# A change to a kernel

A Trainium2 kernel in raw Bass for eight cores. Each change is traced through the code before it is run; then its result is given, and at the end why.

## The inputs

From the reference program:

~~~python
D_MODEL = 1024
BATCH = 8
SEQ = 2048
DEPTH = 1
DEC_BATCH = 128
DEC_SEQ = 4
PAST_LEN = 16384
N_META = 16
MIX_WIDTH = D_MODEL
C_CONV = MIX_WIDTH // 2
C_POOL = MIX_WIDTH - C_CONV
CONV_WIDTH = 31
CONV_HIST = CONV_WIDTH - 1
POOL_WINDOWS = (2, 4, 8, 16)
N_POOL_GROUPS = len(POOL_WINDOWS)
POOL_GROUP = C_POOL // N_POOL_GROUPS
POOL_HIST = max(POOL_WINDOWS) - 1
D_IN = 2 * C_CONV + C_POOL
D_FF = ((8 * D_MODEL // 3 + 127) // 128) * 128
EPS = 1e-6
def setup_inputs(seed: int = 0) -> dict:
    key = jax.random.key(seed)
    ks = jax.random.split(key, 24)
    n = jax.random.normal
    f = jnp.float32
    def gain(k, shape):
        return 1.0 + 0.05 * n(k, shape, f)
    return {
        "x_prompt": n(ks[0], (BATCH, SEQ, D_MODEL), f),
        "x_sample": n(ks[1], (DEC_BATCH, DEC_SEQ, D_MODEL), f),
        "state_conv": 0.5 * n(ks[2], (DEPTH, DEC_BATCH, CONV_HIST, C_CONV), f),
        "state_pool": n(ks[3], (DEPTH, DEC_BATCH, POOL_HIST, C_POOL), f),
        "meta_tokens": n(ks[4], (N_META, D_MODEL), f),
        "norm_ffn1": gain(ks[5], (DEPTH, D_MODEL)),
        "w_ffn1_gate": n(ks[6], (DEPTH, D_MODEL, D_FF), f) * D_MODEL ** -0.5,
        "w_ffn1_up": n(ks[7], (DEPTH, D_MODEL, D_FF), f) * D_MODEL ** -0.5,
        "w_ffn1_down": n(ks[8], (DEPTH, D_FF, D_MODEL), f) * D_FF ** -0.5,
        "norm_mix": gain(ks[9], (DEPTH, D_MODEL)),
        "w_in": n(ks[10], (DEPTH, D_MODEL, D_IN), f) * D_MODEL ** -0.5,
        "b_in": 0.02 * n(ks[11], (DEPTH, D_IN), f),
        "w_dw": n(ks[12], (DEPTH, CONV_WIDTH, C_CONV), f) * CONV_WIDTH ** -0.5,
        "b_dw": 0.02 * n(ks[13], (DEPTH, C_CONV), f),
        "ln_conv_g": gain(ks[14], (DEPTH, C_CONV)),
        "ln_conv_b": 0.02 * n(ks[15], (DEPTH, C_CONV), f),
        "w_pool": n(ks[16], (DEPTH, N_POOL_GROUPS, POOL_GROUP, POOL_GROUP), f) * POOL_GROUP ** -0.5,
        "pool_scale": gain(ks[17], (DEPTH, C_POOL)),
        "w_out": n(ks[18], (DEPTH, MIX_WIDTH, D_MODEL), f) * MIX_WIDTH ** -0.5,
        "b_out": 0.02 * n(ks[19], (DEPTH, D_MODEL), f),
        "norm_ffn2": gain(ks[20], (DEPTH, D_MODEL)),
        "w_ffn2_gate": n(ks[21], (DEPTH, D_MODEL, D_FF), f) * D_MODEL ** -0.5,
        "w_ffn2_up": n(ks[22], (DEPTH, D_MODEL, D_FF), f) * D_MODEL ** -0.5,
        "w_ffn2_down": n(ks[23], (DEPTH, D_FF, D_MODEL), f) * D_FF ** -0.5,
        "norm_final": gain(jax.random.fold_in(key, 99), (D_MODEL,)),
    }
~~~

## The kernel

This version passes the check below. Parts that the changes do not touch are left out, as marked.

~~~python
import numpy as np
import concourse.bass as bass
import concourse.mybir as mybir
from contextlib import ExitStack
from concourse.bass_utils import run_bass_kernel_spmd
F32 = mybir.dt.float32
BF16 = mybir.dt.bfloat16
AF = mybir.ActivationFunctionType
ALU = mybir.AluOpType
D = 1024
KC = 8
DFF = 2816
JC = 22
CC = 512
NMETA = 16
SEQ = 2048
PT = NMETA + SEQ
NSS = 16
DSEQ = 4
ST = NSS * DSEQ
T = PT + ST
CONV_W = 31
CH = 30
PH = 15
PX = 16
WINS = (2, 4, 8, 16)
EPS = 1e-6
COL0 = (0, 1024)
NG = (1024, 1104)
NP = (1024, 1040)
TILES = (((0, 512), (512, 512)), ((0, 368), (368, 368), (736, 368)))
BLOCKS = (tuple(range(0, 8)), tuple(range(8, 17)))
NB = 17
C_BIN, C_BDW, C_LNG, C_LNB, C_PSC, C_WDW = 0, 12, 16, 20, 24, 28
NCONST = C_WDW + CONV_W * 4
NW = 12
WSLOT = 2048
DSL = 11
OSL = 4
NSTG = 5
NBO = 4
NXN = 3
NSG = 4
HMAX = 1104
CV = (1, 2)
LN_AT = (4, 3)
class Signal:
    def __init__(self, es, nc, name, events, step=1):
        self.s = es.enter_context(nc.semaphore(name))
        self.step = step
        self.value = {e: (i + 1) * step for i, e in enumerate(events)}
    def at(self, event):
        return self.value[event]
    def total(self):
        return len(self.value) * self.step
def rows_of(b):
    return min(128, T - b * 128)
def group_of(b):
    return 0 if b < 8 else 1
def local(b):
    return b * 128 - COL0[group_of(b)]
# ... lines 62 to 77 left out
def blocks_in(G, t):
    c, n = TILES[G][t]
    return [b for b in BLOCKS[G] if local(b) < c + n and local(b) + rows_of(b) > c]
def halves(G):
    b0, b1 = BLOCKS[G][-2:]
    return [(b, i) for b in BLOCKS[G][:-2] for i in range(2)] + [(b0, 0), (b1, 0), (b0, 1), (b1, 1)]
def gu_order(f, G):
    nt = len(TILES[G])
    if (f, G) != (0, 1):
        return [(j, t) for t in range(nt) for j in (0, 1)] + [(j, t) for j in range(2, JC) for t in range(nt)]
    return [(j, t) for j in range(JC) for t in range(nt)]
def gu_units(f, G, js):
    return [(f"f{f}", G, j, t) for j, t in gu_order(f, G) if j in js]
def z_units(G):
    if G == 0:
        return [("z", 0, c, t) for c in range(6) for t in range(2)]
    first = [("z", 1, c, t) for c in (0, 1) for t in (0, 1)] + [("z", 1, c, 2) for c in (0, 1)]
    return first + [("z", 1, c, t) for c in range(2, 6) for t in range(3)]
ALLJ = tuple(range(JC))
UNITS = (gu_units(0, 0, ALLJ) + gu_units(0, 1, (0,)) + z_units(0) + gu_units(0, 1, ALLJ[1:]) + z_units(1)
         + gu_units(1, 0, ALLJ) + gu_units(1, 1, ALLJ))
UNIT_NO = {u: n for n, u in enumerate(UNITS)}
def down_seq(f, G):
    return [("d", f, b, i) for b, i in halves(G)]
def ln_group(f, G):
    return {(0, 1): 0, (1, 0): 1}.get((f, G))
def cv_seq(G):
    return [("c", G, c, t) for c in range(4) for t in range(len(TILES[G]))]
def q_seq(G):
    return [("q", G, t, g) for t in range(len(TILES[G])) for g in range(4)]
DSEQ_PE = (down_seq(0, 0) + cv_seq(0) + q_seq(0) + down_seq(0, 1) + cv_seq(1) + [("o", b, h) for b in BLOCKS[0] for h in range(2)]
           + q_seq(1) + down_seq(1, 0) + [("o", b, h) for b in BLOCKS[1] for h in range(2)] + down_seq(1, 1))
DNO = {x: n for n, x in enumerate(DSEQ_PE)}
AFTER_LN = (z_units(1)[0:2], gu_units(1, 1, ALLJ)[0:2])
WEIGHTS = ([("gu", 0, 0, j) for j in ALLJ] + [("wd", 0, 0, k) for k in range(DSL)]
           + [("gu", 0, 1, 0)] + [("win", 0, c) for c in range(6)] + [("dg", 0, i) for i in range(CV[0])]
           + [("gu", 0, 1, j) for j in ALLJ[1:]] + [("wd", 0, 1, k) for k in range(DSL)]
           + [("win", 1, c) for c in range(6)] + [("dg", 1, i) for i in range(CV[1])] + [("wout", 0, k) for k in range(OSL)] + [("gu", 1, 0, j) for j in ALLJ] + [("wd", 1, 0, k) for k in range(DSL)]
           + [("wout", 1, k) for k in range(OSL)] + [("gu", 1, 1, j) for j in ALLJ] + [("wd", 1, 1, k) for k in range(DSL)])
WNO = {w: n for n, w in enumerate(WEIGHTS)}
VISITS = ([("n1", b) for b in range(NB)] + [("d1", b) for b in range(NB)] + [("out", b) for b in BLOCKS[0]]
          + [("d2", b) for b in BLOCKS[0]] + [("out", b) for b in BLOCKS[1]] + [("d2", b) for b in BLOCKS[1]])
VNO = {v: n for n, v in enumerate(VISITS)}
NORMED = [v for v in VISITS if v[0] != "d2"]
XNO = {v: n for n, v in enumerate(NORMED)}
KIND = {"n1": 0, "d1": 1, "out": 2}
POOLED = PX + HMAX
NPS = NSS * (PH + DSEQ)
def sg_users():
    users = []
    first = {}
    for u in UNITS:
        first[u] = len(users)
        if u[0] != "z":
            users.append(u)
        elif u[2] < 4:
            users += [u, u]
    return users, first
SG_USERS, SG_FIRST = sg_users()
def build_program():
    nc = bass.Bass("TRN2", target_bir_lowering=False)
    def din(name, shape):
        return nc.dram_tensor(name, list(shape), F32, kind="ExternalInput").ap()
    def dout(name, shape):
        return nc.dram_tensor(name, list(shape), F32, kind="ExternalOutput").ap()
# ... lines 143 to 150 left out
    wd = [din("wd1", (DSL, 128, WSLOT)), din("wd2", (DSL, 128, WSLOT))]
    win = din("win", (6, 128, WSLOT))
    wout = din("wout", (OSL, 128, WSLOT))
# ... lines 154 to 167 left out
    xr = nc.dram_tensor("xr", [T, D], F32).ap()
    es = ExitStack()
    def sb(name, shape, dt=F32):
        return es.enter_context(nc.sbuf_tensor("sb_" + name, list(shape), dt))
    def pst(name, shape, dt=F32):
        return es.enter_context(nc.psum_tensor(name, list(shape), dt))
    with es:
        ring = [sb(f"w{i}", (128, WSLOT), BF16) for i in range(NW)]
        hbuf = sb("h", (128, JC * HMAX), BF16)
        xT_t = [sb("xa", (128, KC * NG[0]), BF16), sb("xb", (128, KC * NG[1]), BF16)]
        stg = [sb(f"stg{i}", (128, D)) for i in range(NSTG)]
        xn_t = [sb(f"xn{i}", (128, D), BF16) for i in range(NXN)]
# ... lines 180 to 190 left out
        ident = sb("ident", (128, 128), BF16)
# ... lines 192 to 207 left out
        psd = [pst(f"psd{i}", (128, 512)) for i in range(2)]
        pst_t = [pst(f"pst{i}", (128, KC, 128), BF16) for i in range(2)]
        h = hbuf[:, :].rearrange("p (j n) -> p j n", n=HMAX)
        xT = [xT_t[G][:, :].rearrange("p (k n) -> p k n", n=NG[G]) for G in range(2)]
# ... lines 212 to 219 left out
        ssums_t = [h32[:, o + i * NPS:o + (i + 1) * NPS] for i in range(2)]
        o += 2 * NPS
        sacc = h32[:, o:o + 4 * ST].rearrange("p (c n) -> p c n", n=ST)
        assert o + 4 * ST <= JC * HMAX // 2
        psext = psx[:, :, PX:].rearrange("p g (s n) -> p g s n", n=PH + DSEQ)
        cnv = [xT[G][:, 0:KC:2, :] for G in range(2)]
        cbf_t += [sg_t[0][:, 0:256].bitcast(BF16), sg_t[0][:, 256:512].bitcast(BF16)]
        csq_t += [sg_t[2][:, 0:256].bitcast(BF16), sg_t[2][:, 256:512].bitcast(BF16)]
        ln_rstd, ln_mr = sg_t[1], sg_t[3]
        def cc(col):
            return consts[:, col:col + 1]
        def seqs(x):
            return x.rearrange("p (s i) -> p s i", i=DSEQ)
        def gu_w(n, a, kc):
            return ring[n % NW][:, (a * KC + kc) * 128:(a * KC + kc + 1) * 128]
        def flat_w(n0, flat):
            return ring[(n0 + flat // 4) % NW][:, flat % 4 * 512:(flat % 4 + 1) * 512]
        def w_src(n):
            w = WEIGHTS[n]
            if w[0] == "gu":
                return wgu[w[1]][w[3], :, :]
            if w[0] == "wd":
                return wd[w[1]][w[3], :, :]
            return {"win": win, "wout": wout, "dg": wdiag}[w[0]][w[2], :, :]
        def sig(name, events, step=1):
            return Signal(es, nc, name, events, step)
        d_const = sig("d_const", ["ident", "consts"], 16)
        d_invc = sig("d_invc", ["invc", "psext"], 16)
        d_cast = sig("d_cast", ["usext", "wpool"], 16)
        d_gb1 = sig("d_gb1", ["g1", "g2"], 16)
        d_gb2 = sig("d_gb2", ["gm", "gf"], 16)
        d_bo = [sig(f"d_bo{i}", range(i, NB, NBO), 16) for i in range(NBO)]
        d_w = [sig(f"d_w{i}", [n for n in range(len(WEIGHTS)) if n % NW == i], 16) for i in range(NW)]
        def pieces(v):
            return segments(v[1]) if v[0] in ("n1", "d1") else [("r", v[1] * 128, 0, rows_of(v[1]))]
        def out_pieces(v):
            if v[0] == "n1":
                return []
            if v[0] == "d2":
                return [x for x in segments(v[1]) if x[0] != "meta"]
            return [("r", v[1] * 128, 0, rows_of(v[1]))]
# ... lines 261 to 263 left out
        d_old = sig("d_old", range(2), 16)
        d_new = sig("d_new", ["ncp", "npp", "ncs", "nps"], 16)
        pe_g = sig("pe_g", UNITS)
        pe_u = sig("pe_u", UNITS)
        pe_d = sig("pe_d", DSEQ_PE)
        pe_wd = sig("pe_wd", [("wd", 0, 0, k) for k in range(DSL - 1)] + [("wd", 0, 1, k) for k in range(DSL - 1)]
                    + [("wout", 0, k) for k in (0, 2)] + [("wd", 1, 0, k) for k in range(DSL - 1)] + [("wout", 1, k) for k in (0, 2)]
                    + [("wd", 1, 1, k) for k in range(DSL - 1)])
        pe_t = sig("pe_t", NORMED)
        ln_steps = [(G, t, c) for G in range(2) for t in range(len(TILES[G])) for c in range(4)]
        ln_tiles = [(G, t) for G in range(2) for t in range(len(TILES[G]))]
        pe_ln = sig("pe_ln", ln_tiles)
        a_g = sig("a_g", UNITS)
# ... lines 277 to 279 left out
        a_t = sig("a_t", NORMED)
# ... lines 281 to 292 left out
        for f, G in ((0, 0), (0, 1), (2, 0), (1, 0), (2, 1), (1, 1)):
# ... lines 294 to 306 left out
        def weight_landed(n):
            return d_w[n % NW].s, d_w[n % NW].at(n)
        def weight_used(n):
# ... lines 310 to 314 left out
            if w[0] == "dg":
                return pe_d.s, pe_d.at(cv_seq(w[1])[-1])
            if w in pe_wd.value:
                return pe_wd.s, pe_wd.at(w)
            if w[0] == "wd":
                return pe_d.s, pe_d.at(("d", w[1], BLOCKS[w[2]][-1], 1))
            return pe_d.s, pe_d.at(("o", BLOCKS[w[1]][-1], w[2] // 2))
        def x_landed(v):
            x = d_x[VNO[v] % NSTG]
            return x.s, x.at((v, len(pieces(v)) - 1))
        def stored(v):
            x = d_st[VNO[v] % NSTG]
            return x.s, x.at((v, len(out_pieces(v)) - 1))
        def stage(v):
            return stg[VNO[v] % NSTG]
        def store(e, v):
            for k, (kind, r0, p0, nr) in enumerate(out_pieces(v)):
                dst = {"p": yp, "s": ys, "r": xr}[kind]
                e.dma_start(out=dst[r0:r0 + nr, :], in_=stage(v)[p0:p0 + nr, :]).then_inc(d_st[VNO[v] % NSTG].s, 16)
        def norm_kind(f):
            return "n1" if f == "f0" else "out"
        block = es.enter_context(nc.Block())
        @block.tensor
        def _(e):
            def free_pair(u):
                n = UNIT_NO[u]
                if n < 2:
                    return None, None
                was = UNITS[n - 2]
                if was[0] == "z":
                    return (a_g.s, a_g.at(was)), (a_b.s, a_b.at(was))
                return (a_g.s, a_g.at(was)), (v_un.s, v_un.at(was))
            def unit(u, w):
# ... lines 348 to 351 left out
                if j == 0:
                    k = "d1" if kind == "z" else norm_kind(kind)
                    e.wait_ge(a_t.s, a_t.at((k, blocks_in(G, t)[-1])))
                e.wait_ge(*weight_landed(n))
                for g in range(2):
# ... lines 357 to 361 left out
                for kc in range(KC):
                    ins = e.matmul(psg[pair][:, 0:N], lhsT=gu_w(n, 0, kc), rhs=xT[G][:, kc, c0:c0 + N], start=(kc == 0), stop=(kc == KC - 1))
                ins.then_inc(pe_g.s, 1)
                if free_u:
                    e.wait_ge(*free_u)
# ... lines 367 to 369 left out
            def gate_up(f, G, j, t):
                unit((f"f{f}", G, j, t), ("gu", f, G, j))
            def free_d(x):
                n = DNO[x]
                if n >= 2:
                    was = DSEQ_PE[n - 2]
                    if was[0] == "d":
                        e.wait_ge(v_x.s, v_x.at(((f"d{was[1] + 1}", was[2]), was[3])))
                    elif was[0] == "o":
                        e.wait_ge(v_x.s, v_x.at((("out", was[1]), was[2])))
                    elif was[0] == "q":
                        e.wait_ge(a_q.s, a_q.at(was))
                    else:
                        e.wait_ge(a_cv.s, a_cv.at(was))
            def down(f, b, half):
                G = group_of(b)
# ... lines 386 to 391 left out
                for j in range(JC):
# ... lines 393 to 395 left out
                    if b == BLOCKS[G][0] and flat % 4 == 0:
                        e.wait_ge(*weight_landed(n0 + flat // 4))
                    ins = e.matmul(psd[DNO[x] % 2][0:rows, :], lhsT=h[:, j, c0:c0 + rows], rhs=flat_w(n0, flat), start=(j == 0), stop=(j == JC - 1))
                    if b == BLOCKS[G][-1] and flat % 4 == 3 and flat // 4 < DSL - 1:
                        ins.then_inc(pe_wd.s, 1)
                ins.then_inc(pe_d.s, 1)
            def conv(G):
                n0 = WNO["dg", G, 0]
                for i in range(CV[G]):
                    e.wait_ge(*weight_landed(n0 + i))
                e.wait_ge(v_un.s, v_un.at(("z", G, 3, len(TILES[G]) - 1)))
                if G == 1:
                    e.wait_ge(v_hist.s, v_hist.at(3))
                for c in range(4):
                    for t, (c0, N) in enumerate(TILES[G]):
                        x = ("c", G, c, t)
                        Np = min(N, NP[G] - c0)
                        bank = psd[DNO[x] % 2]
                        free_d(x)
                        for k in range(4 * CV[G]):
                            w = ring[(n0 + k // 4) % NW][:, (k % 4 * 4 + c) * 128:(k % 4 * 4 + c + 1) * 128]
                            ins = e.matmul(bank[:, 0:Np], lhsT=w, rhs=ubuf[:, c, c0 + k:c0 + k + Np], start=(k == 0), stop=(k == 4 * CV[G] - 1))
                        ins.then_inc(pe_d.s, 1)
            def out(b):
                G = group_of(b)
                rows = rows_of(b)
                c0 = local(b)
                n0 = WNO["wout", G, 0]
                if b == BLOCKS[G][0]:
                    e.wait_ge(a_q.s, a_q.at(q_seq(G)[-1]))
                t_of = [t for t, (tc, n) in enumerate(TILES[G]) if tc < c0 + rows][-1]
                e.wait_ge(a_c.s, a_c.at((G, t_of, 3)))
                for half in range(2):
                    x = ("o", b, half)
                    free_d(x)
                    for k in range(KC):
                        flat = half * KC + k
                        if b == BLOCKS[G][0] and flat % 4 == 0:
                            e.wait_ge(*weight_landed(n0 + flat // 4))
                        lhs = cnv[G][:, k, c0:c0 + rows] if k < 4 else qbuf[:, k - 4, c0:c0 + rows]
                        ins = e.matmul(psd[DNO[x] % 2][0:rows, :], lhsT=lhs, rhs=flat_w(n0, flat), start=(k == 0), stop=(k == KC - 1))
                        if b == BLOCKS[G][-1] and k == 3:
                            ins.then_inc(pe_wd.s, 1)
                    ins.then_inc(pe_d.s, 1)
            def transpose(v):
                n = XNO[v]
                rows = rows_of(v[1])
                e.wait_ge(v_xn.s, v_xn.at(v))
                if n >= 2:
                    e.wait_ge(a_t.s, a_t.at(NORMED[n - 2]))
                for kc in range(KC):
                    ins = e.transpose(out=pst_t[n % 2][:, kc, 0:rows], in_=xn_t[n % NXN][0:rows, kc * 128:(kc + 1) * 128], identity=ident[0:rows, 0:rows])
                ins.then_inc(pe_t.s, 1)
            def q(G, t, g):
                x = ("q", G, t, g)
                c0, N = TILES[G][t]
                free_d(x)
                e.wait_ge(v_dd.s, v_dd.at((G, g)))
                e.matmul(psd[DNO[x] % 2][:, 0:N], lhsT=wpool_b[:, g, :], rhs=qbuf[:, g, c0:c0 + N], start=True, stop=True).then_inc(pe_d.s, 1)
            def ln_stats(G, t):
                N = TILES[G][t][1]
                if t == 0:
                    e.wait_ge(v_un.s, v_un.at(gu_units(G, 1 - G, ALLJ)[-1]))
                elif t >= 2:
                    e.wait_ge(v_ln.s, v_ln.at((G, t - 2, 2)))
                for c in range(4):
                    e.wait_ge(a_cs.s, a_cs.at((G, t, c)))
                    e.matmul(psg[t % 2][:, 0:N], lhsT=ones_ln[:, :], rhs=cbf_t[c][:, 0:N], start=(c == 0), stop=(c == 3), skip_group_check=True)
                    ins = e.matmul(psu[t % 2][:, 0:N], lhsT=ones_ln[:, :], rhs=csq_t[c][:, 0:N], start=(c == 0), stop=(c == 3), skip_group_check=True)
                ins.then_inc(pe_ln.s, 1)
            def down_phase(f, G):
                g = ln_group(f, G)
                done = []
                for b, half in halves(G):
# ... lines 470 to 476 left out
                    if g is not None and 0 <= t < len(TILES[g]):
                        ln_stats(g, t)
            e.wait_ge(v_const.s, v_const.total())
            for b in range(4):
                transpose(("n1", b))
# ... lines 482 to 529 left out
        def _(e):
            def sg_free(u, i):
                k = SG_FIRST[u] + i
                if k >= NSG:
                    e.wait_ge(v_un.s, v_un.at(SG_USERS[k - NSG]))
                return sg_t[k % NSG]
            def silu(f, G, j, t):
                u = (f"f{f}", G, j, t)
                N = TILES[G][t][1]
                dst = sg_free(u, 0)
                e.wait_ge(pe_g.s, pe_g.at(u))
                e.activation(out=dst[:, 0:N], in_=psg[UNIT_NO[u] % 2][:, 0:N], func=AF.Silu).then_inc(a_g.s, 1)
            def z(G, c, t):
                u = ("z", G, c, t)
                c0, N = TILES[G][t]
                pair = UNIT_NO[u] % 2
                if c < 4:
                    th, ah = sg_free(u, 0), sg_free(u, 1)
                    e.wait_ge(pe_g.s, pe_g.at(u))
                    e.activation(out=ah[:, 0:N], in_=psg[pair][:, 0:N], func=AF.Identity, bias=hb[:, c:c + 1], scale=0.5).then_inc(a_g.s, 1)
                    e.wait_ge(pe_u.s, pe_u.at(u))
                    e.activation(out=th[:, 0:N], in_=psu[pair][:, 0:N], func=AF.Tanh, bias=hb[:, 4 + c:5 + c], scale=0.5).then_inc(a_b.s, 1)
                    return
                Np = min(N, NP[G] - c0)
                for i, (bank, ready, done) in enumerate(((psg, pe_g, a_g), (psu, pe_u, a_b))):
# ... lines 555 to 557 left out
                    if N > Np:
                        ins = e.activation(out=psext[:, g, :, PH:PH + DSEQ], in_=seqs(bank[pair][:, Np:N]), func=AF.Identity, bias=cc(C_BIN + 8 + g))
                    ins.then_inc(done.s, 1)
            def deviation(v):
                n = VNO[v]
                rows = rows_of(v[1])
                if v[0] == "n1":
                    e.wait_ge(*x_landed(v))
                else:
                    e.wait_ge(v_x.s, v_x.at((v, 1)))
                    if v[0] != "d2":
                        store(e, v)
                junk = xn_t[XNO[v] % NXN] if v in XNO else xn_t[n % NXN]
                if v in XNO and XNO[v] >= NXN:
                    e.wait_ge(pe_t.s, pe_t.at(NORMED[XNO[v] - NXN]))
                e.activation(out=junk[0:rows, :], in_=stage(v)[0:rows, :], func=AF.Square, accum_out=ss[0:rows, n:n + 1]).then_inc(a_ss.s, 1)
                e.wait_ge(a_ss.s, a_ss.at(v))
                e.activation(out=sd[0:rows, n:n + 1], in_=ss[0:rows, n:n + 1], func=AF.Sqrt, scale=1.0 / D, bias=epsc[0:rows, 0:1]).then_inc(a_sd.s, 1)
            def evacuate(v):
                b = v[1]
                rows = rows_of(b)
                e.wait_ge(pe_t.s, pe_t.at(v))
                e.activation(out=xT[group_of(b)][:, :, local(b):local(b) + rows], in_=pst_t[XNO[v] % 2][:, :, 0:rows], func=AF.Copy).then_inc(a_t.s, 1)
            def q(G, t, g):
                x = ("q", G, t, g)
                c0, N = TILES[G][t]
                e.wait_ge(pe_d.s, pe_d.at(x))
                e.activation(out=qbuf[:, g, c0:c0 + N], in_=psd[DNO[x] % 2][:, 0:N], func=AF.Identity, scale=cc(C_PSC + g)).then_inc(a_q.s, 1)
            def conv(G):
                for c in range(4):
                    for t, (c0, N) in enumerate(TILES[G]):
                        x = ("c", G, c, t)
                        Np = min(N, NP[G] - c0)
                        e.wait_ge(pe_d.s, pe_d.at(x))
                        e.activation(out=c32[G][:, c, c0:c0 + Np], in_=psd[DNO[x] % 2][:, 0:Np], func=AF.Identity, bias=cc(C_BDW + c)).then_inc(a_cv.s, 1)
            def ln_copies(G, t):
                c0, N = TILES[G][t]
                if t:
                    e.wait_ge(pe_ln.s, pe_ln.at((G, t - 1)))
                else:
                    e.wait_ge(v_un.s, v_un.at(gu_units(G, 1 - G, ALLJ)[-1]))
                for c in range(4):
                    e.wait_ge(v_cv.s, v_cv.at((G, c, CONV_W - 1)))
                    e.activation(out=cbf_t[c][:, 0:N], in_=c32[G][:, c, c0:c0 + N], func=AF.Copy)
                    e.activation(out=csq_t[c][:, 0:N], in_=c32[G][:, c, c0:c0 + N], func=AF.Square).then_inc(a_cs.s, 1)
            def ln_mean(G, t):
                N = TILES[G][t][1]
                e.wait_ge(pe_ln.s, pe_ln.at((G, t)))
                if t:
                    e.wait_ge(v_ln.s, v_ln.at((G, t - 1, 3)))
                e.activation(out=ln_rstd[:, 0:N], in_=psg[t % 2][:, 0:N], func=AF.Square).then_inc(a_mean.s, 1)
            def ln_std(G, t):
                N = TILES[G][t][1]
                e.wait_ge(v_ln.s, v_ln.at((G, t, 0)))
                e.activation(out=ln_rstd[:, 0:N], in_=ln_rstd[:, 0:N], func=AF.Sqrt).then_inc(a_std.s, 1)
            def ln_out(G, t):
                c0, N = TILES[G][t]
                e.wait_ge(v_ln.s, v_ln.at((G, t, 4)))
                if t:
                    e.wait_ge(a_c.s, a_c.at((G, t - 1, 3)))
                for c in range(4):
                    e.activation(out=cnv[G][:, c, c0:c0 + N], in_=c32[G][:, c, c0:c0 + N], func=AF.Silu, bias=cc(C_LNB + c), scale=cc(C_LNG + c)).then_inc(a_c.s, 1)
            def ln_first(i):
                if i == 3:
                    ln_copies(0, 0)
                elif i == 4:
                    ln_mean(0, 0)
                    ln_copies(0, 1)
                    ln_std(0, 0)
                elif i == 5:
                    ln_mean(0, 1)
                elif i == 6:
                    ln_std(0, 1)
# ... lines 631 to 647 left out
            def store_y(b):
                e.wait_ge(v_y.s, v_y.at(("d2", b)))
                store(e, ("d2", b))
            def down_phase(f, G):
                for i, b in enumerate(BLOCKS[G]):
                    if (f, G) == (1, 0) and i:
                        store_y(b - 1)
                    deviation((f"d{f + 1}", b))
                    if f == 0 and 1 <= i < len(BLOCKS[G]) - 1:
                        evacuate(("d1", b - 1))
                    if (f, G) == (0, 1):
                        ln_first(i)
                    if (f, G) == (1, 0):
                        ln_second(i)
# ... lines 662 to 664 left out
            e.activation(out=sd[:, len(VISITS) - 1:], in_=epsc[:, 0:1], func=AF.Sqrt)
            for b in range(4):
                deviation(("n1", b))
            for b in range(4):
                evacuate(("n1", b))
            deviation(("n1", 4))
            for b in range(4, 7):
                deviation(("n1", b + 1))
                evacuate(("n1", b))
            evacuate(("n1", 7))
            e.wait_ge(d_const.s, d_const.total())
            for j, t in gu_order(0, 0):
                silu(0, 0, j, t)
                if t == 0 and 5 <= j < 14:
                    deviation(("n1", 3 + j))
                if t == 1 and 6 <= j < 15:
                    evacuate(("n1", 2 + j))
            down_phase(0, 0)
            for t in range(3):
                silu(0, 1, 0, t)
# ... lines 685 to 695 left out
            down_phase(0, 1)
            e.wait_ge(d_invc.s, d_invc.total())
            for _, _, c, t in z_units(1):
                z(1, c, t)
# ... lines 700 to 730 left out
        def _(e):
            pending = {"conv": []}
            def hidden(f, G, j, t):
                u = (f"f{f}", G, j, t)
                c0, N = TILES[G][t]
                k = SG_FIRST[u] % NSG
                e.wait_ge(a_g.s, a_g.at(u))
                e.wait_ge(pe_u.s, pe_u.at(u))
                e.tensor_tensor(out=h[:, j, c0:c0 + N], in0=psu[UNIT_NO[u] % 2][:, 0:N], in1=sg_t[k][:, 0:N], op=ALU.mult).then_inc(v_un.s, 1)
            def inverse(v):
                n = VNO[v]
                rows = rows_of(v[1])
                e.wait_ge(a_sd.s, a_sd.at(v))
                e.reciprocal(out=rs[0:rows, n:n + 1], in_=sd[0:rows, n:n + 1]).then_inc(v_rs.s, 1)
                e.wait_ge(v_rs.s, v_rs.at(v))
            def normalise(v):
                n = VNO[v]
                rows = rows_of(v[1])
                inverse(v)
                gain = {"n1": gb1, "d1": gb2, "out": gb1}[v[0]]
                e.scalar_tensor_tensor(out=xn_t[XNO[v] % NXN][0:rows, :], in0=stage(v)[0:rows, :], scalar=rs[0:rows, n:n + 1], in1=gain[0:rows, :],
                                       op0=ALU.mult, op1=ALU.mult).then_inc(v_xn.s, 1)
            def residual(v, i, x, scale):
                rows = rows_of(v[1])
                part = stage(v)[0:rows, i * 512:(i + 1) * 512]
                if i == 0:
                    e.wait_ge(*x_landed(v))
                e.wait_ge(pe_d.s, pe_d.at(x))
                e.scalar_tensor_tensor(out=part, in0=psd[DNO[x] % 2][0:rows, :], scalar=scale, in1=part, op0=ALU.mult, op1=ALU.add).then_inc(v_x.s, 1)
# ... lines 760 to 772 left out
            def conv(count):
                for _ in range(min(count, len(pending["conv"]))):
                    G, c, k = pending["conv"].pop(0)
                    Np = NP[G]
                    acc = c32[G][:, c, 0:Np]
                    if k == 4 * CV[G]:
                        e.wait_ge(a_cv.s, a_cv.at(("c", G, c, len(TILES[G]) - 1)))
                    else:
                        e.wait_ge(v_cv.s, v_cv.at((G, c, k - 1)))
                    ins = e.scalar_tensor_tensor(out=acc, in0=ubuf[:, c, k:k + Np], scalar=cc(C_WDW + k * 4 + c), in1=acc, op0=ALU.mult, op1=ALU.add)
                    ins.then_inc(v_cv.s, 1)
            def history():
                for c in range(4):
                    e.tensor_copy(out=ubuf[:, c, 0:CH], in_=ubuf[:, c, NP[0]:NP[0] + CH]).then_inc(v_hist.s, 1)
            def sample_conv(c):
                if c:
                    e.wait_ge(v_sc.s, v_sc.at((c - 1, 1)))
                u = usext[:, c, :, :]
                windows = bass.AP(tensor=u.tensor, offset=u.offset, ap=[u.ap[0], u.ap[1], [1, DSEQ], [1, CONV_W]])
                taps = consts[:, C_WDW:C_WDW + 4 * CONV_W].rearrange("p (k c) -> p c k", c=4)[:, c, :]
                e.tensor_tensor(out=sprod, in0=windows, in1=taps.unsqueeze(1).unsqueeze(1).broadcast_to([128, NSS, DSEQ, CONV_W]), op=ALU.mult).then_inc(v_sc.s, 1)
                e.wait_ge(v_sc.s, v_sc.at((c, 0)))
                e.tensor_reduce(out=seqs(sacc[:, c, :]), in_=sprod, op=ALU.add, axis=mybir.AxisListType.X).then_inc(v_sc.s, 1)
            def sample_bias(c):
                e.wait_ge(v_sc.s, v_sc.at((c, 1)))
                e.tensor_scalar(out=c32[1][:, c, NP[1]:NG[1]], in0=sacc[:, c, :], scalar1=cc(C_BDW + c), scalar2=None, op0=ALU.add)
# ... lines 799 to 838 left out
            def ln_var(G, t):
                N = TILES[G][t][1]
                e.wait_ge(a_mean.s, a_mean.at((G, t)))
                e.scalar_tensor_tensor(out=ln_rstd[:, 0:N], in0=psu[t % 2][:, 0:N], scalar=EPS, in1=ln_rstd[:, 0:N], op0=ALU.add, op1=ALU.subtract).then_inc(v_ln.s, 1)
            def ln_inverse(G, t):
                N = TILES[G][t][1]
                e.wait_ge(a_std.s, a_std.at((G, t)))
                e.reciprocal(out=ln_rstd[:, 0:N], in_=ln_rstd[:, 0:N]).then_inc(v_ln.s, 1)
                e.wait_ge(v_ln.s, v_ln.at((G, t, 1)))
                e.tensor_tensor(out=ln_mr[:, 0:N], in0=psg[t % 2][:, 0:N], in1=ln_rstd[:, 0:N], op=ALU.mult).then_inc(v_ln.s, 1)
            def ln_scale(G, t):
                c0, N = TILES[G][t]
                x = c32[G][:, :, c0:c0 + N]
                e.wait_ge(v_ln.s, v_ln.at((G, t, 2)))
                e.tensor_tensor(out=x, in0=x, in1=ln_rstd[:, 0:N].unsqueeze(1).broadcast_to([128, 4, N]), op=ALU.mult).then_inc(v_ln.s, 1)
            def ln_shift(G, t):
                c0, N = TILES[G][t]
                x = c32[G][:, :, c0:c0 + N]
                e.wait_ge(v_ln.s, v_ln.at((G, t, 3)))
                e.tensor_tensor(out=x, in0=x, in1=ln_mr[:, 0:N].unsqueeze(1).broadcast_to([128, 4, N]), op=ALU.subtract).then_inc(v_ln.s, 1)
# ... lines 859 to 875 left out
                elif n == 15:
                    ln_scale(0, 1)
                elif n == 16:
                    ln_shift(0, 1)
            def beside_second(n):
                if n < 6:
                    conv(2 if n < 5 else len(pending["conv"]))
                elif n == 8:
                    ln_var(1, 0)
                elif n == 9:
                    ln_inverse(1, 0)
                elif n == 10:
                    ln_scale(1, 0)
                elif n == 11:
                    ln_var(1, 1)
                    ln_shift(1, 0)
                elif n == 12:
                    ln_inverse(1, 1)
                elif n == 13:
                    ln_scale(1, 1)
                elif n == 14:
                    ln_var(1, 2)
                    ln_shift(1, 1)
                elif n == 15:
                    ln_inverse(1, 2)
            def down_phase(f, G):
                for n, (b, i) in enumerate(halves(G)):
                    v = (f"d{f + 1}", b)
                    residual(v, i, ("d", f, b, i), 0.5)
                    if (f, G) == (0, 1):
                        beside_first(n)
                    if (f, G) == (1, 0):
                        beside_second(n)
                    if i == 1 and f == 0:
                        normalise(v)
                    if i == 1 and f == 1:
                        finish(v)
            def out_phase(G):
                for i, b in enumerate(BLOCKS[G]):
                    v = ("out", b)
                    residual(v, 0, ("o", b, 0), 1.0)
                    if i:
                        normalise(("out", b - 1))
                    residual(v, 1, ("o", b, 1), 1.0)
                    if G == 1 and i == 0:
                        ln_scale(1, 2)
                    elif G == 1 and i == 1:
                        ln_shift(1, 2)
                normalise(v)
            def finish(v):
                n = VNO[v]
                rows = rows_of(v[1])
                inverse(v)
                x = stage(v)[0:rows, :]
                e.scalar_tensor_tensor(out=x, in0=x, scalar=rs[0:rows, n:n + 1], in1=gb2[0:rows, :], op0=ALU.mult, op1=ALU.mult).then_inc(v_y.s, 1)
# ... lines 931 to 933 left out
            e.memset(psx[:, :, 0:PX], 0.0).then_inc(v_const.s, 1)
            e.wait_ge(d_const.s, d_const.total())
            e.tensor_copy(out=ident[:, :], in_=ident32[:, :]).then_inc(v_const.s, 1)
            e.tensor_scalar(out=hb[:, :], in0=consts[:, C_BIN:C_BIN + 8], scalar1=0.5, scalar2=None, op0=ALU.mult).then_inc(v_hb.s, 1)
            e.wait_ge(d_gb1.s, d_gb1.at("g1"))
# ... lines 939 to 948 left out
            for _, _, c, t in z_units(0):
                if c < 4:
                    z(0, c, t)
            e.wait_ge(d_invc.s, d_invc.total())
            pending["conv"] = [x for x in conv_order if x[0] == 0]
            conv(3)
# ... lines 955 to 962 left out
            down_phase(0, 1)
            e.wait_ge(d_cast.s, d_cast.total())
            for _, _, c, t in z_units(1):
                if c < 4:
                    z(1, c, t)
            for c in range(4):
                sample_conv(c)
            e.wait_ge(pe_u.s, pe_u.at(z_units(1)[-1]))
            for c in range(4):
                sample_bias(c)
            pending["conv"] = [x for x in conv_order if x[0] == 1]
            conv(4)
            e.wait_ge(d_gb1.s, d_gb1.at("g2"))
            out_phase(0)
            for i, (j, t) in enumerate(gu_order(1, 0)):
                hidden(1, 0, j, t)
                if i in (2, 5, 8, 11):
                    window_sums(1, i // 3)
# ... lines 981 to 991 left out
        def _(e):
            sent = {"n": 0}
            def cast_load(count=1):
                for _ in range(count):
                    n = sent["n"]
                    if n >= len(WEIGHTS):
                        return
                    sent["n"] = n + 1
                    if n >= NW:
                        e.wait_ge(*weight_used(n - NW))
                    e.dma_start(out=ring[n % NW][:, :], in_=w_src(n), max_dma_last_dim=8192).then_inc(d_w[n % NW].s, 16)
            def add_bias(b):
                rows = rows_of(b)
                bo = d_bo[b % NBO]
                e.wait_ge(*stored(("d1", b)))
                if b >= NBO:
                    e.wait_ge(bo.s, bo.at(b - NBO))
                e.dma_start(out=xr[b * 128:b * 128 + rows, :], in_=gains["bout"][0:rows, :], accum_op=ALU.add, max_dma_last_dim=4096).then_inc(bo.s, 16)
            e.wait_ge(*x_landed(("n1", 1)))
            cast_load()
            e.wait_ge(*x_landed(("n1", 5)))
            cast_load()
            e.wait_ge(*x_landed(("n1", 7)))
            cast_load(NW - 2)
            e.dma_start(out=usext[:, :, :, :].rearrange("p c s n -> p (c s n)"), in_=sconv_t[:, :], max_dma_last_dim=8192).then_inc(d_cast.s, 16)
            e.dma_start(out=wpool_b[:, :, :].rearrange("p g n -> p (g n)"), in_=wpool[:, :]).then_inc(d_cast.s, 16)
            cast_load(JC)
            for b in BLOCKS[0][:-2]:
                add_bias(b)
            cast_load(DSL)
            for b in BLOCKS[0][-2:]:
                add_bias(b)
            cast_load(1 + 6 + CV[0] + JC - 1 + DSL)
            for b in BLOCKS[1][:-2]:
                add_bias(b)
            cast_load(6)
            for b in BLOCKS[1][-2:]:
                add_bias(b)
            cast_load(len(WEIGHTS))
        @block.sync
        def _(e):
            def load(n):
                v = VISITS[n]
                if n >= NSTG:
                    was = VISITS[n - NSTG]
                    if was[0] != "n1":
                        e.wait_ge(*stored(was))
                    if was in XNO:
                        e.wait_ge(v_xn.s, v_xn.at(was))
                if v[0] == "out":
                    bo = d_bo[v[1] % NBO]
                    e.wait_ge(bo.s, bo.at(v[1]))
                elif v[0] == "d2":
                    e.wait_ge(*stored(("out", v[1])))
                for k, (kind, r0, p0, nr) in enumerate(pieces(v)):
                    src = {"meta": meta, "p": xp, "s": xs, "r": xr}[kind]
                    e.dma_start(out=stage(v)[p0:p0 + nr, :], in_=src[r0:r0 + nr, :]).then_inc(d_x[n % NSTG].s, 16)
            def store_last(b):
                e.wait_ge(v_y.s, v_y.at(("d2", b)))
                store(e, ("d2", b))
            load(0)
            e.dma_start(out=gb1[:, :], in_=gains["g1"][:, :]).then_inc(d_gb1.s, 16)
            last = list(BLOCKS[1])
            for n in range(1, len(VISITS)):
                v = VISITS[n]
                if n >= NSTG and VISITS[n - NSTG] == ("d2", last[0]):
                    store_last(last.pop(0))
                if v == ("n1", 8):
                    e.wait_ge(pe_u.s, pe_u.at(("f0", 0, 0, 1)))
                load(n)
                if v == ("n1", 13):
                    e.dma_start(out=gb2[:, :], in_=gains["gm"][:, :]).then_inc(d_gb2.s, 16)
                    e.dma_start(out=invc[:, :], in_=invc_d[:, :]).then_inc(d_invc.s, 16)
                    e.dma_start(out=psx[:, :, PX:], in_=spool_t[:, :].rearrange("p (g n) -> p g n", n=NPS)).then_inc(d_invc.s, 16)
                    e.dma_start(out=ncs_old[:, :], in_=sconv[:, DSEQ * CC:CH * CC]).then_inc(d_old.s, 16)
                    e.dma_start(out=nps_old[:, :], in_=spool[:, DSEQ * CC:PH * CC]).then_inc(d_old.s, 16)
                if v == ("d1", 4):
                    e.wait_ge(v_xn.s, v_xn.at(("n1", NB - 1)))
                    e.dma_start(out=gb1[:, :], in_=gains["g2"][:, :]).then_inc(d_gb1.s, 16)
                if v == ("d2", 0):
                    e.wait_ge(v_xn.s, v_xn.at(("d1", NB - 1)))
                    e.dma_start(out=gb2[:, :], in_=gains["gf"][:, :]).then_inc(d_gb2.s, 16)
            e.wait_ge(v_un.s, v_un.at(("z", 1, 3, 2)))
            e.dma_start(out=ncp[:, :], in_=utail[:, :, :].rearrange("p c n -> p (c n)")).then_inc(d_new.s, 16)
            e.dma_start(out=ncs_new[:, :], in_=usnew[:, :, :].rearrange("p c n -> p (c n)")).then_inc(d_new.s, 16)
            e.wait_ge(v_dd.s, v_dd.at((1, 3)))
            e.dma_start(out=npp[:, :].rearrange("p (c n) -> p c n", n=PH), in_=ptail[:, :, PX - PH:]).then_inc(d_new.s, 16)
            e.dma_start(out=nps_new[:, :], in_=psnew[:, :, :].rearrange("p c n -> p (c n)")).then_inc(d_new.s, 16)
            for b in last:
                store_last(b)
            for x in (*d_st, d_old, d_new):
                e.wait_ge(x.s, x.total())
    return nc
_CACHE = {}
def _consts_array(inp):
    c = np.zeros((128, NCONST), np.float32)
    def put(col, vec):
        v = np.asarray(vec, np.float32).reshape(-1, 128)
        c[:, col:col + v.shape[0]] = v.T
# ... lines 1091 to 1099 left out
def _gu_layout(wa, wb, cols_a, cols_b):
    n = len(cols_a)
    out = np.empty((n, 128, 2, KC, 128), np.float32)
    wa4 = wa.reshape(KC, 128, -1, 128)
    wb4 = wb.reshape(KC, 128, -1, 128)
    for i in range(n):
        out[i, :, 0] = wa4[:, :, cols_a[i], :].transpose(1, 0, 2)
        out[i, :, 1] = wb4[:, :, cols_b[i], :].transpose(1, 0, 2)
    return out.reshape(n, 128, WSLOT)
def _half_layout(w):
    k = w.shape[0] // 128
    p = w.reshape(k, 128, 2, 512).transpose(2, 0, 1, 3).reshape(2 * k // 4, 4, 128, 512)
    return np.ascontiguousarray(p.transpose(0, 2, 1, 3), np.float32).reshape(2 * k // 4, 128, WSLOT)
def _diag_layout(w):
    out = np.zeros((max(CV), 128, 4, 4, 128), np.float32)
    for i in range(max(CV)):
        for k in range(4):
            for c in range(4):
                np.fill_diagonal(out[i, :, k, c, :], w[4 * i + k, c * 128:(c + 1) * 128])
    return out.reshape(max(CV), 128, WSLOT)
def _state_layout(s, room):
    n, p, _ = s.shape
    out = np.zeros((128, 4, n, p + room), np.float32)
    out[:, :, :, :p] = s.reshape(n, p, 4, 128).transpose(3, 2, 0, 1)
    return out.reshape(128, -1)
def _rows(a):
    return np.asarray(a).reshape(128, 4, -1).transpose(2, 1, 0).reshape(-1, CC)
# ... lines 1127 to 1180 left out
~~~

## The check

Each version is built for the chip and then run in the instruction-level simulator with its race detector on. The run must end, and the outputs must be finite and agree with the reference within bounds. A version can fail by a data race, a semaphore race, a deadlock, NaN or inf, wrong values, a read of memory that it has not written, or a refusal by the build. The simulator fills memory that was never written with NaN and refuses most reads of bytes that still belong to an earlier tile.

## Change 1, to the kernel above

~~~diff
--- before.py
+++ after.py
@@ -113,7 +113,7 @@
            + [("gu", 0, 1, 0)] + [("win", 0, c) for c in range(6)] + [("dg", 0, i) for i in range(CV[0])]
            + [("gu", 0, 1, j) for j in ALLJ[1:]] + [("wd", 0, 1, k) for k in range(DSL)]
            + [("win", 1, c) for c in range(6)] + [("dg", 1, i) for i in range(CV[1])] + [("wout", 0, k) for k in range(OSL)] + [("gu", 1, 0, j) for j in ALLJ] + [("wd", 1, 0, k) for k in range(DSL)]
-           + [("wout", 1, k) for k in range(OSL)] + [("gu", 1, 1, j) for j in ALLJ] + [("wd", 1, 1, k) for k in range(DSL)])
+           + [("gu", 1, 1, j) for j in ALLJ] + [("wd", 1, 1, k) for k in range(DSL)])
 WNO = {w: n for n, w in enumerate(WEIGHTS)}
 VISITS = ([("n1", b) for b in range(NB)] + [("d1", b) for b in range(NB)] + [("out", b) for b in BLOCKS[0]]
           + [("d2", b) for b in BLOCKS[0]] + [("out", b) for b in BLOCKS[1]] + [("d2", b) for b in BLOCKS[1]])
@@ -223,9 +223,15 @@
         assert o + 4 * ST <= JC * HMAX // 2
         psext = psx[:, :, PX:].rearrange("p g (s n) -> p g s n", n=PH + DSEQ)
         cnv = [xT[G][:, 0:KC:2, :] for G in range(2)]
+        wout_b = xT_t[0][:, :]
         cbf_t += [sg_t[0][:, 0:256].bitcast(BF16), sg_t[0][:, 256:512].bitcast(BF16)]
         csq_t += [sg_t[2][:, 0:256].bitcast(BF16), sg_t[2][:, 256:512].bitcast(BF16)]
         ln_rstd, ln_mr = sg_t[1], sg_t[3]
+        def pst_of(v):
+            n = XNO[v]
+            if n in (2, 3):
+                return psd[n - 2][:, :].bitcast(BF16).rearrange("p (k n) -> p k n", n=128)
+            return pst_t[n % 2]
         def cc(col):
             return consts[:, col:col + 1]
         def seqs(x):
@@ -245,6 +251,7 @@
             return Signal(es, nc, name, events, step)
         d_const = sig("d_const", ["ident", "consts"], 16)
         d_invc = sig("d_invc", ["invc", "psext"], 16)
+        d_wo = sig("d_wo", range(OSL), 16)
         d_cast = sig("d_cast", ["usext", "wpool"], 16)
         d_gb1 = sig("d_gb1", ["g1", "g2"], 16)
         d_gb2 = sig("d_gb2", ["gm", "gf"], 16)
@@ -267,7 +274,7 @@
         pe_u = sig("pe_u", UNITS)
         pe_d = sig("pe_d", DSEQ_PE)
         pe_wd = sig("pe_wd", [("wd", 0, 0, k) for k in range(DSL - 1)] + [("wd", 0, 1, k) for k in range(DSL - 1)]
-                    + [("wout", 0, k) for k in (0, 2)] + [("wd", 1, 0, k) for k in range(DSL - 1)] + [("wout", 1, k) for k in (0, 2)]
+                    + [("wout", 0, k) for k in (0, 2)] + [("wd", 1, 0, k) for k in range(DSL - 1)]
                     + [("wd", 1, 1, k) for k in range(DSL - 1)])
         pe_t = sig("pe_t", NORMED)
         ln_steps = [(G, t, c) for G in range(2) for t in range(len(TILES[G])) for c in range(4)]
@@ -318,7 +325,7 @@
                 return pe_wd.s, pe_wd.at(w)
             if w[0] == "wd":
                 return pe_d.s, pe_d.at(("d", w[1], BLOCKS[w[2]][-1], 1))
-            return pe_d.s, pe_d.at(("o", BLOCKS[w[1]][-1], w[2] // 2))
+            return pe_d.s, pe_d.at(("o", BLOCKS[0][-1], w[2] // 2))
         def x_landed(v):
             x = d_x[VNO[v] % NSTG]
             return x.s, x.at((v, len(pieces(v)) - 1))
@@ -420,9 +427,11 @@
                 G = group_of(b)
                 rows = rows_of(b)
                 c0 = local(b)
-                n0 = WNO["wout", G, 0]
+                n0 = WNO["wout", 0, 0]
                 if b == BLOCKS[G][0]:
                     e.wait_ge(a_q.s, a_q.at(q_seq(G)[-1]))
+                    if G == 1:
+                        e.wait_ge(d_wo.s, d_wo.total())
                 t_of = [t for t, (tc, n) in enumerate(TILES[G]) if tc < c0 + rows][-1]
                 e.wait_ge(a_c.s, a_c.at((G, t_of, 3)))
                 for half in range(2):
@@ -430,21 +439,22 @@
                     free_d(x)
                     for k in range(KC):
                         flat = half * KC + k
-                        if b == BLOCKS[G][0] and flat % 4 == 0:
+                        if b == BLOCKS[0][0] and flat % 4 == 0:
                             e.wait_ge(*weight_landed(n0 + flat // 4))
+                        w = flat_w(n0, flat) if G == 0 else wout_b[:, flat * 512:(flat + 1) * 512]
                         lhs = cnv[G][:, k, c0:c0 + rows] if k < 4 else qbuf[:, k - 4, c0:c0 + rows]
-                        ins = e.matmul(psd[DNO[x] % 2][0:rows, :], lhsT=lhs, rhs=flat_w(n0, flat), start=(k == 0), stop=(k == KC - 1))
-                        if b == BLOCKS[G][-1] and k == 3:
+                        ins = e.matmul(psd[DNO[x] % 2][0:rows, :], lhsT=lhs, rhs=w, start=(k == 0), stop=(k == KC - 1))
+                        if b == BLOCKS[0][-1] and k == 3:
                             ins.then_inc(pe_wd.s, 1)
                     ins.then_inc(pe_d.s, 1)
             def transpose(v):
                 n = XNO[v]
                 rows = rows_of(v[1])
                 e.wait_ge(v_xn.s, v_xn.at(v))
-                if n >= 2:
-                    e.wait_ge(a_t.s, a_t.at(NORMED[n - 2]))
+                if n >= 4:
+                    e.wait_ge(a_t.s, a_t.at(NORMED[n - 4 if n < 6 else n - 2]))
                 for kc in range(KC):
-                    ins = e.transpose(out=pst_t[n % 2][:, kc, 0:rows], in_=xn_t[n % NXN][0:rows, kc * 128:(kc + 1) * 128], identity=ident[0:rows, 0:rows])
+                    ins = e.transpose(out=pst_of(v)[:, kc, 0:rows], in_=xn_t[n % NXN][0:rows, kc * 128:(kc + 1) * 128], identity=ident[0:rows, 0:rows])
                 ins.then_inc(pe_t.s, 1)
             def q(G, t, g):
                 x = ("q", G, t, g)
@@ -577,7 +587,7 @@
                 b = v[1]
                 rows = rows_of(b)
                 e.wait_ge(pe_t.s, pe_t.at(v))
-                e.activation(out=xT[group_of(b)][:, :, local(b):local(b) + rows], in_=pst_t[XNO[v] % 2][:, :, 0:rows], func=AF.Copy).then_inc(a_t.s, 1)
+                e.activation(out=xT[group_of(b)][:, :, local(b):local(b) + rows], in_=pst_of(v)[:, :, 0:rows], func=AF.Copy).then_inc(a_t.s, 1)
             def q(G, t, g):
                 x = ("q", G, t, g)
                 c0, N = TILES[G][t]
@@ -668,13 +678,16 @@
             for b in range(4):
                 evacuate(("n1", b))
             deviation(("n1", 4))
-            for b in range(4, 7):
-                deviation(("n1", b + 1))
-                evacuate(("n1", b))
-            evacuate(("n1", 7))
+            for b in range(5, 8):
+                deviation(("n1", b))
+                if b < 7:
+                    evacuate(("n1", b - 1))
             e.wait_ge(d_const.s, d_const.total())
             for j, t in gu_order(0, 0):
                 silu(0, 0, j, t)
+                if (j, t) == (0, 0):
+                    evacuate(("n1", 6))
+                    evacuate(("n1", 7))
                 if t == 0 and 5 <= j < 14:
                     deviation(("n1", 3 + j))
                 if t == 1 and 6 <= j < 15:
@@ -879,7 +892,7 @@
                     ln_shift(0, 1)
             def beside_second(n):
                 if n < 6:
-                    conv(2 if n < 5 else len(pending["conv"]))
+                    conv(3 - n % 2 if n < 5 else len(pending["conv"]))
                 elif n == 8:
                     ln_var(1, 0)
                 elif n == 9:
@@ -971,7 +984,7 @@
             for c in range(4):
                 sample_bias(c)
             pending["conv"] = [x for x in conv_order if x[0] == 1]
-            conv(4)
+            conv(6)
             e.wait_ge(d_gb1.s, d_gb1.at("g2"))
             out_phase(0)
             for i, (j, t) in enumerate(gu_order(1, 0)):
@@ -1007,6 +1020,8 @@
                 if b >= NBO:
                     e.wait_ge(bo.s, bo.at(b - NBO))
                 e.dma_start(out=xr[b * 128:b * 128 + rows, :], in_=gains["bout"][0:rows, :], accum_op=ALU.add, max_dma_last_dim=4096).then_inc(bo.s, 16)
+            def cast_until(w):
+                cast_load(WNO[w] + NW + 1 - sent["n"])
             e.wait_ge(*x_landed(("n1", 1)))
             cast_load()
             e.wait_ge(*x_landed(("n1", 5)))
@@ -1015,18 +1030,23 @@
             cast_load(NW - 2)
             e.dma_start(out=usext[:, :, :, :].rearrange("p c s n -> p (c s n)"), in_=sconv_t[:, :], max_dma_last_dim=8192).then_inc(d_cast.s, 16)
             e.dma_start(out=wpool_b[:, :, :].rearrange("p g n -> p (g n)"), in_=wpool[:, :]).then_inc(d_cast.s, 16)
-            cast_load(JC)
-            for b in BLOCKS[0][:-2]:
-                add_bias(b)
-            cast_load(DSL)
-            for b in BLOCKS[0][-2:]:
-                add_bias(b)
-            cast_load(1 + 6 + CV[0] + JC - 1 + DSL)
-            for b in BLOCKS[1][:-2]:
-                add_bias(b)
-            cast_load(6)
-            for b in BLOCKS[1][-2:]:
-                add_bias(b)
+            for j in range(1, JC):
+                cast_until(("gu", 0, 1, j))
+                if j % 2 and j < 17:
+                    add_bias(BLOCKS[0][j // 2])
+            cast_until(("win", 1, 5))
+            e.wait_ge(pe_d.s, pe_d.at(("o", BLOCKS[0][-2], 1)))
+            for j in range(JC):
+                cast_until(("gu", 1, 0, j))
+                if j % 2 and j < 19:
+                    add_bias(BLOCKS[1][j // 2])
+            e.wait_ge(pe_u.s, pe_u.at(gu_units(1, 0, ALLJ)[-1]))
+            for k in range(OSL):
+                e.dma_start(out=wout_b[:, k * WSLOT:(k + 1) * WSLOT], in_=wout[k, :, :], max_dma_last_dim=8192).then_inc(d_wo.s, 16)
+            cast_until(("wd", 1, 0, 2))
+            for b in BLOCKS[1][1::2]:
+                e.wait_ge(pe_d.s, pe_d.at(("o", b, 1)))
+                cast_load()
             cast_load(len(WEIGHTS))
         @block.sync
         def _(e):
@@ -1050,9 +1070,10 @@
                 e.wait_ge(v_y.s, v_y.at(("d2", b)))
                 store(e, ("d2", b))
             load(0)
+            load(1)
             e.dma_start(out=gb1[:, :], in_=gains["g1"][:, :]).then_inc(d_gb1.s, 16)
             last = list(BLOCKS[1])
-            for n in range(1, len(VISITS)):
+            for n in range(2, len(VISITS)):
                 v = VISITS[n]
                 if n >= NSTG and VISITS[n - NSTG] == ("d2", last[0]):
                     store_last(last.pop(0))
@@ -1068,7 +1089,7 @@
                 if v == ("d1", 4):
                     e.wait_ge(v_xn.s, v_xn.at(("n1", NB - 1)))
                     e.dma_start(out=gb1[:, :], in_=gains["g2"][:, :]).then_inc(d_gb1.s, 16)
-                if v == ("d2", 0):
+                if v == ("d2", 4):
                     e.wait_ge(v_xn.s, v_xn.at(("d1", NB - 1)))
                     e.dma_start(out=gb2[:, :], in_=gains["gf"][:, :]).then_inc(d_gb2.s, 16)
             e.wait_ge(v_un.s, v_un.at(("z", 1, 3, 2)))
~~~

### Trace

1. The hunks in order.
 - `WEIGHTS` loses its four `("wout", 1, k)` entries.
 - `wout_b = xT_t[0][:, :]` is added, and `pst_of(v)` maps transposes 2 and 3 onto `psd[0]` and `psd[1]`.
 - Semaphore `d_wo` gets four events; `pe_wd` loses the two `("wout", 1, k)` events.
 - `weight_used` for wout names `BLOCKS[0][-1]`.
 - `out(b)` reads ring slots for G=0 and `wout_b` for G=1.
 - `transpose` waits differently; `evacuate` uses `pst_of`.
 - ACT moves evacuations 6 and 7 behind the first `silu`.
 - `beside_second` and `conv(6)` redistribute the taps.
 - gpsimd gets `cast_until`, a new spread of `add_bias`, the `wout_b` loads and extra `pe_d`/`pe_u` waits.
 - sync issues `load(1)` before g1 and moves the gf load from `("d2", 0)` to `("d2", 4)`.

2. Weight numbers. gu(0,0) is 0..21, wd(0,0) 22..32, gu(0,1,0) 33, win0 34..39, dg0 40, gu(0,1,1..21) 41..61, wd(0,1) 62..72, win1 73..78, dg1 79..80, wout0 81..84, gu(1,0) 85..106, wd(1,0) 107..117, gu(1,1) 118..139, wd(1,1) 140..150. Slots are `n % NW` on both the load and read sides, and `d_w` is built from `len(WEIGHTS)`, so renumbering stays consistent.

3. Does `pe_wd` still count in event order? In `out`, `if b == BLOCKS[0][-1] and k == 3` fires for b=7 in halves 0 and 1, giving two increments for wout k=0 and k=2. Block 16 no longer increments. The order wd(0,1), wout0, wd(1,0), wd(1,1) matches `DSEQ_PE`. Slots k=1 and k=3 are released by `("o", 7, 0)` and `("o", 7, 1)`, after flats 4..7 and 12..15. The counts agree.

4. Can `cast_until` starve PE? It loads through `WNO[w] + NW`, whose last wait is that w itself has been used.
 - First trip: `("gu", 0, 1, 1)` is 41, so 12..53 are loaded, each waiting for use of n-12. The load of n=53 waits on 41, itself loaded at n=41 after 29 was used.
 - j=21 reaches 73.
 - `("win", 1, 5)` reaches 90, needing 62..78 used; wd(0,1) is resident and each win1 chunk follows as its predecessor slot frees.
 - The wait on `("o", 6, 1)` then needs only dg1 and wout0 (79..84), which are resident, and gu(1,0) 85..90 is there as well if PE starts two early units.
 - j=0 of gu(1,0) reaches 97; j=21 reaches 118, which includes all of wd(1,0), so down(1,0) has its weights.
 - `("wd", 1, 0, 2)` reaches 121.
 - The waits on `("o", 9/11/13/15, 1)` add 122..125. out(1) needs no ring weight, and the two early gu(1,1) units in `AFTER_LN` need only 118 and 119.
 
 No cycle appears.

5. Do biases still reach every block before its reload? Odd j from 1 to 15 gives indices 0..7, all of `BLOCKS[0]`. Odd j from 1 to 17 gives 0..8, all of `BLOCKS[1]`. `add_bias` keeps `stored(("d1", b))` and the `b - NBO` wait, and the order stays 0..16, so each `d_bo` semaphore has one transfer in flight. Sync waits for `bo.at(b)` at `out` loads: out 0 is visit 34, needed after down(0,1), while bias 0 follows use of gu(0,1,1). Out 8 is visit 50 and already waits for the store of visit 45, d2 3, while bias 8 follows gu(1,0,1). Nothing earlier needs them.

6. Is `xT_t[0]` free when `wout_b` is filled? Its width is 8*1024 = 8192 bf16; four chunks of 2048 fill it exactly. Readers of `xT[0]` are z(0), gu(0,0), gu(1,0), and out(0) through `cnv[0]`. gpsimd waits for `pe_u.at(gu_units(1, 0, ALLJ)[-1])`. The Trainium skill says matmuls complete in program order, so this increment covers all those reads. ACT's writes by `evacuate(("out", b))`, b in 0..7, precede it, since unit j==0 waits `a_t`. After that, `evacuate` for 8..16 goes to `xT[1]`, and `ln_out(1, t)` writes `cnv[1]`, also `xT[1]`. The definition of `c32` lies in left-out lines 212 to 219 and that of the first `cbf_t` entries in left-out lines 180 to 190; no printed line puts a later write in `xT_t[0]`.

7. Is the read of `wout_b` ordered? At b=8, `out` waits `d_wo.s >= 64`, the total of four transfers. The Trainium skill warns that intermediate counts of a shared DMA semaphore prove nothing; only the full total is used here, so all four have landed. Slices `flat*512` for flat 0..15 match the `_half_layout` chunk order. The float32-to-bf16 cast is issued from gpsimd, where the skill allows casts. This closes the new name.

8. Transposes in `psd`. The bank is 512 fp32, 2 KiB, viewed as 8 by 128 bf16, the same bytes as `pst_t`. n=2 writes `psd[0]`, n=3 `psd[1]`, both unused before. n=4 and n=5 wait `a_t` of 0 and 1, the last users of `pst_t[0]` and `pst_t[1]`; n=6 and n=7 wait on 4 and 5. The next `psd` users are `DSEQ_PE` items 0 and 1, where `free_d` waits for nothing. Could down(0,0) overwrite an unread transpose? Unit `("f0", 0, 0, 0)` comes earlier on PE and waits `a_t` of block 3, which ACT raises only after reading n=2 and n=3. Closed. Rewritten contents start with `start=(j == 0)`.

9. Does delaying evacuations 6 and 7 deadlock? ACT runs dev 5, evac 4, dev 6, evac 5, dev 7, then `silu(0,0,0,0)`. That unit needs `a_t` of block 3 only (tile 0 is blocks 0..3). Transposes 6 and 7, if PE issues them first, wait on `a_t` of 4 and 5, already given. Dev 7 waits `pe_t` of 4. Should PE place units 0 and 1 before the transposes instead (lines 482 on are left out), `free_pair` returns None for both, so PE proceeds. Unit 2 needs block 7, which ACT evacuates before its next silu. `a_t` order stays 0..7, then 8.

10. Sync. `load(1)` early changes only DMA order, and the loop starts at 2, so no visit repeats. Visit `("d2", 4)` is 46; its slot predecessor is 41, `("out", 7)`, and it depends on no d2 result. `("d2", 5)` would depend on d2 0. So gf is still requested before any `finish` must end. The `v_xn` wait on d1 16 remains and protects gm.

11. Taps. `conv(6)` then 3,2,3,2,3 and the rest at n=5 drains the same list in the same order, so `v_cv` values hold. Each call keeps its `a_cv` or `v_cv(k-1)` wait. The extra two taps before `out_phase(0)` need PE's conv(1), which precedes out(0) in `DSEQ_PE` and depends on no later vector work.

12. Forecast. No step found a fault. The riskiest new access is the `wout_b` load over `xT_t[0]`, closed on one side by the `pe_u` wait and on the other by `d_wo.total()`. Remaining doubt sits in left-out aliases and PE's left-out issue order. A pass is expected.

Verdict before the run: it passes the check (chance of passing: 87 in 100).

### Result

The version passed the check. It also gave the right result on a Trainium2 chip.

## Why change 1 passed

A near version deadlocked:

~~~text
DeadlockException: Deadlock detected!
simulate(): machine quiescent with 5 timeline(s) still parked — deadlock:
  Core 0: DVE waits for SP, SP waits for ACT, ACT waits for DVE.
  Core 0: DVE is stuck at I-11115 (EventSemaphore, just before kernel.py:772): d_gb2 (Sem105) is 16 and must be >= 32. SP I-12106 (DMACopy, kernel.py:1094) would add 16, but comes 4 instructions after I-12102, where SP is stuck.
  Core 0: SP is stuck at I-12102 (EventSemaphore, just before kernel.py:1068): d_st2 (Sem129) is 80 and must be >= 96. ACT I-9357 (DMACopy, kernel.py:340) would add 16, but comes 5 instructions after I-9352, where ACT is stuck; 6 more instructions would add to it.
[cut]
~~~

From that version to this one:

~~~diff
--- before.py
+++ after.py
@@ -1090,5 +1090,5 @@
                     e.wait_ge(v_xn.s, v_xn.at(("n1", NB - 1)))
                     e.dma_start(out=gb1[:, :], in_=gains["g2"][:, :]).then_inc(d_gb1.s, 16)
-                if v == ("d2", 5):
+                if v == ("d2", 4):
                     e.wait_ge(v_xn.s, v_xn.at(("d1", NB - 1)))
                     e.dma_start(out=gb2[:, :], in_=gains["gf"][:, :]).then_inc(d_gb2.s, 16)
~~~

The easiest place to break was the moved gf load. SP issues it right after `load(n)` for `("d2", 4)`, visit 46. That load waits for slot 1's previous user, visit 41, `("out", 7)`, through `stored(was)` and `v_xn`, and for the store of `("out", 4)`. All come from the out phase, which DVE runs before it needs gf.

One visit later the order closes a cycle. `("d2", 5)` is visit 47, slot 2, and 47 - 5 = 42 is `("d2", 0)`. The near version put gf after that load. SP then sat on d_st2 at 80, needing 96. Slot 2 has five earlier stores, d1 0, 5, 10, 15 and out 3, which make 80; the sixth is d2 0's. DVE sat with d_gb2 at 16 needing 32, and SP's I-12106, the gf load, comes after its parked I-12102. ACT's store I-9357 comes five instructions after its parked I-9352, likely the `v_x` wait in `deviation(("d2", 0))`. The DVE wait's own line is left out.

The deciding rule is from the code: SP runs its list in order, so gf may not follow a load that waits for a d2 store. `("d2", 4)` is the last visit that satisfies it.

The trace in hindsight. The forecast was right. Step 10 decided it: visit 46's slot predecessor is 41, `("out", 7)`, and "`("d2", 5)` would depend on d2 0", the cycle the near version's run then showed. Step 10 spoke of `finish`; the message places the DVE wait before the first d2 work, likely in `residual`, and the step's order still holds. Steps 6, 8 and 9 rested on left-out aliases and PE issue order; the passing run found no fault there, and the chip run gave the right result.

To carry over. When a load is moved along a DMA queue behind slot-recycling loads, find which slot user each preceding load waits for, and check that no such wait needs an engine that is itself waiting for the moved load.
